# A change to a kernel

A Trainium2 kernel in Tile. Each change is traced through the code before it is run; then its result is given, and at the end why.

## The inputs

From the reference program:

~~~python
D_MODEL = 1024
BATCH = 1
SEQ = 2048
DEPTH = 1
D_MIX = D_MODEL
GDN_HEADS = 4
GDN_DK = 128
GDN_DV = 128
GDN_CHUNK = 64
CONV_K = 4
A_LOG_MIN = 1.0
A_LOG_MAX = 8.0
DIFF_HEADS = 4
DIFF_D = 64
ROPE_THETA = 10000.0
Q_BLOCK = 128
LAMBDA_STD = 0.1
EPS = 1e-6
SUBLN_EPS = 1e-5
GDN_QK = GDN_HEADS * GDN_DK
GDN_V = GDN_HEADS * GDN_DV
DIFF_QK = DIFF_HEADS * 2 * DIFF_D
DIFF_V = DIFF_HEADS * 2 * DIFF_D
SPLIT_SIZES = (GDN_QK, GDN_QK, GDN_V, GDN_V, GDN_HEADS, GDN_HEADS,
               DIFF_QK, DIFF_QK, DIFF_V, DIFF_V)
D_IN_PROJ = sum(SPLIT_SIZES)
CONV_CH = 2 * GDN_QK + GDN_V
kernel_name = "hybrid_gdn_diffattn_parallel_heads"
_drawn_inputs = setup_inputs
def setup_inputs(seed: int = 0) -> dict:
    key = jax.random.key(seed)
    ks = jax.random.split(key, 16)
    nrm = lambda k, shape, std: jax.random.normal(k, shape, jnp.float32) * std
    return {
        "x": jax.random.normal(ks[0], (BATCH, SEQ, D_MODEL), jnp.float32),
        "w_norm": 1.0 + nrm(ks[1], (DEPTH, D_MODEL), 0.02),
        "w_in": nrm(ks[2], (DEPTH, D_MODEL, D_IN_PROJ), D_MODEL ** -0.5),
        "conv_w": nrm(ks[3], (DEPTH, CONV_K, CONV_CH), CONV_K ** -0.5),
        "a_log": jnp.log(jax.random.uniform(ks[4], (DEPTH, GDN_HEADS), jnp.float32, A_LOG_MIN, A_LOG_MAX)),
        "dt_bias": nrm(ks[5], (DEPTH, GDN_HEADS), 0.1),
        "gdn_norm_w": 1.0 + nrm(ks[6], (DEPTH, GDN_DV), 0.02),
        "q_norm_w": 1.0 + nrm(ks[7], (DEPTH, DIFF_D), 0.02),
        "k_norm_w": 1.0 + nrm(ks[8], (DEPTH, DIFF_D), 0.02),
        "lambda_q1": nrm(ks[9], (DEPTH, DIFF_D), LAMBDA_STD),
        "lambda_k1": nrm(ks[10], (DEPTH, DIFF_D), LAMBDA_STD),
        "lambda_q2": nrm(ks[11], (DEPTH, DIFF_D), LAMBDA_STD),
        "lambda_k2": nrm(ks[12], (DEPTH, DIFF_D), LAMBDA_STD),
        "subln_w": 1.0 + nrm(ks[13], (DEPTH, 2 * DIFF_D), 0.02),
        "w_out": nrm(ks[14], (DEPTH, D_MIX, D_MODEL), D_MIX ** -0.5),
    }
def setup_inputs(seed=0):
    import zlib
    import numpy as np
    out = dict(_drawn_inputs(seed))
    spreads = {}
    factors = {'w_norm': 2.973,
     'dt_bias': 8.0,
     'gdn_norm_w': 27.946,
     'q_norm_w': 8.0,
     'k_norm_w': 8.0,
     'lambda_q1': 28.092,
     'lambda_k1': 42.113,
     'lambda_k2': 26.976,
     'subln_w': 34.266,
     'lambda_q2': 8.0}
    for name, (base, spread) in spreads.items():
        noise = np.random.default_rng([zlib.crc32(name.encode()), seed]).standard_normal(out[name].shape)
        drawn = base * np.exp(spread * noise) if base else spread * noise
        out[name] = __import__('jax').numpy.asarray(drawn.astype(out[name].dtype))
    for name, factor in factors.items():
        out[name] = (out[name] * factor).astype(out[name].dtype)
    return out
~~~

## The kernel

This version passes the check below. Parts that the changes do not touch are left out, as marked.

~~~python
import math
from contextlib import ExitStack
import concourse.bass as bass
import concourse.tile as tile
from concourse import mybir
from concourse._compat import with_exitstack
F32 = mybir.dt.float32
F32R = mybir.dt.float32r
BF16 = mybir.dt.bfloat16
AF = mybir.ActivationFunctionType
ALU = mybir.AluOpType
AX = mybir.AxisListType
PSUM = bass.MemoryType.PSUM
DRAM = bass.MemoryType.DRAM
P = 128
S = 2048
D = 1024
KT = D // P
H = 4
EPS = 1e-6
SUBLN_EPS = 1e-5
FLT_MAX = 3.4028234e38
LAM_INIT = 0.8 - 0.6 * math.exp(-0.3 * 0)
COL_QA, COL_KA, COL_VA, COL_ZA, COL_BA = 0, 512, 1024, 1536, 2048
COL_QB, COL_KB, COL_VB, COL_ZB = 2056, 2568, 3080, 3592
HALF = 1024
TB = 512
NC = S // P
class Flow:
    class Engine:
        def __init__(self, flow, engine, name):
            self.flow, self.engine, self.name = flow, engine, name
        def __getattr__(self, op):
            call = getattr(self.engine, op)
            def emit(*args, **kw):
# ... lines 36 to 58 left out
                fl.lock = self.name == "POOL" or self.name == "DVE" and (
                    two or fast and out.space != PSUM and "accum_out" not in kw)
                reads = [a.name for a in (src, *(kw.get(k) for k in ("in1", "scalar", "scalar1", "scale", "bias")))
                         if hasattr(a, "name")]
                fl.op(self.name, ns, reads)
                fl.lock = False
                fl.wrote = out.name
                return call(*args, **kw)
            return emit
    def __init__(self, nc):
        self.nc = nc
        self.free = {"PE": 0.0, "ACT": 0.0, "DVE": 0.0, "POOL": 0.0, "SP": 0.0, "DMA": 0.0}
        self.busy = {e: 0.0 for e in self.free}
        self.scalar = self.Engine(self, nc.scalar, "ACT")
        self.vector = self.Engine(self, nc.vector, "DVE")
        self.gpsimd = self.Engine(self, nc.gpsimd, "POOL")
        self.streams, self.rings = [], {}
        self.tables, self.table = {AF.Silu: 0, AF.Exp: 1, AF.Ln: 2}, None
        self.wrote = None
        self.end, self.t, self.last = 0.0, 0.0, None
        self.slack, self.dmas, self.under = 0, [], 0.0
        self.mode = (128, 128)
        self.lock, self.locks = False, {"DVE": [], "POOL": []}
    @staticmethod
    def signal(a, b):
        if a is None:
            return 0
        if a == b:
            return {"DVE": 130, "ACT": 150, "POOL": 100}.get(a, 0)
        return 280 if b == "PE" else 200 if a == "PE" else 80 if a == "POOL" else 160
    def after(self, b):
        return self.end + self.signal(self.last, b)
    def op(self, engine, ns, reads=()):
        if engine != self.last:
            self.t = self.after(engine)
            self.last = engine
        elif self.wrote in reads:
            self.t = max(self.t, self.after(engine))
        s = max(self.free[engine], self.t)
        if self.lock:
            for a, b in self.locks["POOL" if engine == "DVE" else "DVE"]:
                if a <= s < b:
                    s = b
# ... lines 102 to 105 left out
    def mm(self, out, lhsT, rhs, **kw):
        n = math.prod(rhs.shape[1:])
        rows, parts = {F32: (2, 2)}.get(lhsT.dtype, (1, 1))
        share = 0.5 if lhsT.dtype == F32R and lhsT.shape[0] == 64 else 1
        mode = tuple(128 if d > 64 else 64 if d > 32 else 32 for d in (lhsT.shape[0], lhsT.shape[-1]))
        if mode != self.mode:
            self.op("PE", 93)
            self.mode = mode
        ns = rows * n / 2.4 + (4 if parts > 1 else 11 if n < 512 else 16)
        self.passes(parts, max(ns * share, 52), (lhsT.shape[-1] / 1.2 + 2) * share)
        return self.nc.tensor.matmul(out=out, lhsT=lhsT, rhs=rhs, **kw)
    def passes(self, parts, ns, load):
        self.op("PE", max(0, load - self.under) + (parts - 1) * max(ns, load) + ns)
        self.under = ns
    def tr(self, out, in_, identity):
        if self.mode != (128, 128):
            self.op("PE", 93)
            self.mode = (128, 128)
        self.passes(1, 110, 109)
        return self.nc.tensor.transpose(out=out, in_=in_, identity=identity)
    def dma(self, out, in_, run=1024, by="SP", **kw):
        if by == "SP":
            if len(self.dmas) > 7:
                self.free["SP"] = max(self.free["SP"], self.dmas[-8])
            self.op("SP", 475)
        else:
            self.op(by, 60)
            self.end += 415
        s = max(self.free["DMA"], self.end + 650)
        self.free["DMA"] = s + 4 * math.prod(out.shape) / 250 * (2 if run < 512 else 1)
        (self.nc.sync if by == "SP" else self.nc.scalar).dma_start(out=out, in_=in_, **kw)
        if by == "SP":
            self.dmas.append(self.free["DMA"] + 1200)
        return self.free["DMA"] + 1200
    def ring(self, name, n, t=0.0):
        self.rings[name] = [t] * n
    def release(self, name):
        self.rings[name].append(self.after("PE"))
    def pick(self, **cost):
        return min(cost, key=lambda e: max(self.free[e], self.after(e)) + cost[e])
    def on(self, name):
        return {"ACT": self.scalar, "DVE": self.vector, "POOL": self.gpsimd}[name]
    def add(self, gen, priority):
        self.streams.append([priority, 0.0, gen, "PE", None, None])
    def step(self, s, start):
        self.end, self.t, self.last, self.wrote = start, start, None, None
        self.stream = s
        ring, held = s[5], False
        if ring is not None:
            held = ring[0] == "+"
            ring = ring.lstrip("+")
            q = self.rings[ring]
            q.remove(min(q))
        for y in s[2]:
            engine, wait, cond, s[5] = y if len(y) == 4 else (*y, None)
            s[3], s[4] = engine, cond
            if wait is None:
                wait = self.signal(self.last, engine)
            s[1] = wait if callable(wait) else max(start, self.end + wait)
            break
        else:
            self.streams.remove(s)
        if ring is not None and not held:
            self.release(ring)
    def run(self):
        for s in list(self.streams):
            self.step(s, 0.0)
        while self.streams:
            best = None
            for s in self.streams:
                if s[4] is not None and not s[4]():
                    continue
                start = s[1]() if callable(s[1]) else s[1]
                if s[3] == "PE":
                    start += self.slack
                start = max(start, self.free[s[3]])
                if s[5] is not None:
                    q = self.rings.get(s[5].lstrip("+"))
                    if not q:
                        continue
                    start = max(start, min(q))
                key = (round(start / 100), s[0])
                if best is None or key < best[0]:
                    best = (key, s, start)
            assert best is not None, "no piece can go on"
            self.step(best[1], best[2])
@with_exitstack
def hybrid_kernel(ctx: ExitStack, tc: tile.TileContext, x, w_norm, w_in, conv_w, a_log, dt_bias,
                  gdn_norm_w, q_norm_w, k_norm_w, lambda_q1, lambda_k1, lambda_q2, lambda_k2,
                  subln_w, w_out, c_ident, c_le_blk, c_gt, c_mask, c_cos, c_sin, c_eye32, out):
    nc = tc.nc
    x = x[0]
    out = out[0]
    w_in = w_in[0]
    w_out = w_out[0]
    const = ctx.enter_context(tc.tile_pool(name="const", bufs=1))
    dram = ctx.enter_context(tc.tile_pool(name="dram", bufs=1, space=DRAM))
    def r(ap):
        return ap.bitcast(F32R)
    def f(ap):
        return ap.bitcast(F32)
    gdx = [dram.tile([4, P, H, 4, P], F32, name=f"gdx{i}") for i in range(4)]
    l_s = [dram.tile([8, P, H, 192], F32, name=f"l_s{i}") for i in range(2)]
    d_s = [dram.tile([P, 2, 1024], F32, name=f"d_s{i}") for i in range(2)]
    qk_s = [[dram.tile([P, 2, S], F32, name=f"qk{i}_{h}") for h in range(H)] for i in range(2)]
    v_s = [[dram.tile([S, 2 * P], F32, name=f"v{i}_{j}") for j in range(2)] for i in range(2)]
    za_s = dram.tile([S, 512], F32, name="za_s")
    zb_s = [dram.tile([P, S], F32, name=f"zb_s{h}") for h in range(H)]
    o_s = dram.tile([P, 2 * H, S], F32, name="o_s")
    part = dram.tile([S, D], F32, name="part")
    hx_s = [[dram.tile([P, KT, TB], F32, name=f"hx{i}_{j}") for j in range(2)] for i in range(2)]
    fl = Flow(nc)
    mm, tr, dma = fl.mm, fl.tr, fl.dma
    act, dve, pool = fl.scalar, fl.vector, fl.gpsimd
    PE, AC, DV, PO, SP = (("PE", None, None), ("ACT", None, None), ("DVE", None, None), ("POOL", None, None),
                          ("SP", None, None))
    NOW = -5000
    ident = const.tile([P, P], F32, name="ident")
    mhalf = const.tile([P, 1], F32, name="mhalf")
    nc.vector.memset(mhalf, -0.5)
    phalf = const.tile([P, 1], F32, name="phalf")
    nc.vector.memset(phalf, 0.5)
    hist = const.tile([P, 12, 3], F32, name="hist")
    nc.vector.memset(hist, 0.0)
    le_blk = const.tile([P, P + 4], F32, name="le_blk")
    le, blk = le_blk[:, :P], le_blk[:, P:]
    gt = const.tile([P, P], F32R, name="gt")
    cw = const.tile([P, 4, 12], F32, name="cw")
    gnw = const.tile([P, P], F32, name="gnw")
    sub = const.tile([P, 1], F32, name="sub")
    dtb = const.tile([P, H], F32, name="dtb")
    alog = const.tile([P, H], F32, name="alog")
    lams = const.tile([P, 2], F32, name="lams")
    wqk = const.tile([P, 2, 64], F32, name="wqk")
    wng = const.tile([P, 2, 64], F32, name="wng")
    ab = const.tile([P, NC, 8], F32, name="ab")
    lsc = const.tile([P, 2], F32, name="lsc")
    lrec = [const.tile([P, 2, 2], F32, name=f"lrec{i}") for i in range(2)]
    eps_s = const.tile([P, 1], F32, name="eps_s")
    thr = const.tile([P, 1], F32, name="thr")
    names = ("beta", "eg", "neg_eg", "egr", "egl", "ghi", "glo", "sv", "iv")
    stat = [{n: const.tile([P, H, 8], F32, name=f"{n}{i}") for n in names} for i in range(2)]
    tmp = [const.tile([P, H, 8], F32, name=f"tmp{i}") for i in range(3)]
    le_ = const.tile([P, 2], F32, name="le_")
    negl = const.tile([P, 1], F32, name="negl")
    sg = const.tile([P, 1], F32, name="sg")
    ea = const.tile([P, H], F32, name="ea")
    c_done = [0]
    T_C = 9000
    pl, pr_ = ExitStack(), ExitStack()
    def tp_(stack, name, side, bufs=1, **kw):
        return stack.enter_context(tc.tile_pool(name=name, bufs=bufs, side=side, reuse_waits="tile", **kw))
    wk = tp_(pl, "wk", "left")
    wp = tp_(pl, "wp", "left", 2)
    hn = tp_(pl, "hn", "left", 2)
    ps_i = tp_(pl, "ps_i", "left", 3, space=PSUM)
    ps_x = tp_(pl, "ps_x", "left", 2, space=PSUM)
    ga = tp_(pr_, "ga", "right")
# ... lines 264 to 266 left out
    def bcast(src):
        return src[0:1, :].to_broadcast([P, src.shape[1]])
    def consts():
        yield "SP", T_C, None
        dma(out=gnw, in_=bcast(gdn_norm_w))
        c_done[0] = 1
        t0 = ga.tile([P, 1024], F32, name="fsX", tag="fsX")
# ... lines 274 to 281 left out
        tp = ps_g.tile([P, P], F32, name="psg")
        tr(out=tp[:, :48], in_=ct[:48], identity=ident[:48, :48])
        yield DV
        dve.tensor_copy(out=cw.rearrange("p i c -> p (i c)"), in_=tp[:, :48])
        c_done[0] = 2
        for o, i in todo:
            yield "SP", NOW, lambda: n_xl[0] >= XC
            t_c = dma(out=o, in_=i)
        yield SP
        fl.op("SP", 475)
        nc.sync.dma_start(out=sub, in_=subln_w[0].rearrange("(p o) -> p o", o=1), allow_slow_non_contiguous=True)
        yield "DVE", (lambda: t_c + 2000), None
        dve.tensor_copy(out=gt, in_=gt_)
# ... lines 295 to 301 left out
    GA, GD_, GQ, GV, GZ = range(5)
# ... lines 303 to 307 left out
    passes = [(0, g_za[::-1] + g_gd), (1, g_za[::-1] + g_gd + g_at + g_zb), (0, g_at + g_zb)]
    groups = [(ip, half, kind, arg) for ip, (half, gs) in enumerate(passes) for kind, arg in gs]
    def cols(kind, arg):
        if kind == GA:
            return [(COL_ZA + 256 * arg, 256)] + ([(COL_BA, 8)] if arg == 0 else [])
        if kind == GD_:
            return [((COL_QA, COL_KA, COL_VA)[c] + h * P, P) for c, h in arg]
        if kind == GQ:
            return [(COL_QB + arg * P, P), (COL_KB + arg * P, P)]
        return [((COL_VB if kind == GV else COL_ZB) + 256 * arg, 256)]
    NW, NX5, NXB, NTI, NLR = 264, 3, 2, 5, 4
    W = {}
    w_done = [0]
    HX = {}
    x_ready = [{} for _ in range(6)]
    x_used = [0] * 6
    t_wr, t_wd = [0.0, 0.0], [0.0] * len(groups)
    def w_stream():
        for gi, (ip, half, kind, arg) in enumerate(groups):
            rng = cols(kind, arg)
            n = sum(c for _, c in rng)
            if gi == 1:
                fl.stream[0] = 2
            wrs = []
            for kh in range(2):
                yield "SP", (lambda: t_wr[kh]), lambda: n_xl[0] >= (1 + kh, XW)[gi] if gi < 2 else True
                wr = wk.tile([P, 4, NW], F32, name="wr", bufs=2)
                o = 0
                for c0, c in rng:
                    t = dma(out=wr[:, :, o:o + c],
                            in_=w_in[kh * 512:(kh + 1) * 512, c0:c0 + c].rearrange("(k p) c -> p k c", p=P))
                    o += c
                wrs.append((wr, t))
            wh = wl = None
            for kh in range(2):
                wr, t = wrs[kh]
                k4 = slice(kh * 4, kh * 4 + 4)
                yield "SP", NOW, lambda: w_done[0] > gi - 2
                t = max(t, t_wd[gi - 2] if gi > 1 else 0)
                e = min(("ACT", 96 + 3.3 * n), ("DVE", 69 + 2.1 * n), key=lambda a: max(fl.free[a[0]], t) + a[1])[0]
                yield e, (lambda: t), None
                if kh == 0:
                    wh = wp.tile([P, KT, NW], F32R, name="wh")
                    wl = wp.tile([P, KT, NW], F32R, name="wl")
                if e == "ACT":
                    act.activation(wh[:, k4, :n], wr[:, :, :n], AF.Copy)
                else:
                    dve.tensor_copy(out=wh[:, k4, :n], in_=wr[:, :, :n])
                e = WL[gi * 2 + kh] if gi < 2 else fl.pick(DVE=4.2 * n, POOL=8.5 * n)
                yield e, None, None
                fl.on(e).tensor_tensor(out=wl[:, k4, :n], in0=wr[:, :, :n], in1=f(wh[:, k4, :n]), op=ALU.subtract)
                t_wr[kh] = fl.after("SP")
                W[gi] = (wh, wl, *W.get(gi, ())[2:], fl.after("PE"))
    t_xu = [0.0] * 6
    XW = 8
    XC = 8
    WL = ("DVE", "DVE", "DVE", "DVE")
    PX = (2, 0)
    live5, t_5, t_wn, n_xl = [0], [0.0], [], [0]
    wnb = []
    xq, x_buf = {}, [(0.0, "wk")] * NXB
    t_row = []
    wrow = ga.tile([1, D], F32, name="wrow", tag="fsX")
    one = ga.tile([1, P], F32, name="one", tag="qk_a", bufs=2)
    nc.vector.memset(one, 1.0)
    def w_rows():
        for i in range(2):
            yield "PE", (lambda: t_row[0]), lambda: len(t_row) > 0, "+G"
            ps = ps_g.tile([P, TB], F32, name="psg")
            mm(out=ps, lhsT=one, rhs=wrow[:, i * TB:(i + 1) * TB], start=True, stop=True)
            yield DV
            wnb.append(wk.tile([P, TB], F32, name="wnb", tag=f"t1_{i}"))
            dve.tensor_copy(out=wnb[i], in_=ps)
            fl.release("G")
            t_wn.append(fl.after("DVE"))
    def x_load():
        for n in range(16):
            def best():
                b = x_buf + ([(t_5[0], "ga")] if live5[0] < NX5 else [])
                return min(b) if b else None
            yield "SP", (lambda: best()[0]), lambda: best() if n < 8 or w_done[0] >= 3 else None
            bf = best()
            if bf[1] == "wk":
                x_buf.remove(bf)
                xt = wk.tile([P, D], F32, name="xt", bufs=NXB)
            else:
                live5[0] += 1
                xt = ga.tile([P, D], F32, name="x5", bufs=NX5)
            n_xl[0] += 1
            t_x = []
            for hs in ([slice(0, TB), slice(TB, D)] if n == 0 else [slice(0, D)]):
                t_x.append(dma(out=xt[:, hs], in_=x[n * P:(n + 1) * P, hs]))
            xq[n] = (xt, t_x[0], bf[1])
            if n == 0:
                t_row.append(dma(out=wrow, in_=w_norm))
                dma(out=ident, in_=c_ident)
    xs = {}
    def warm():
        z = ga.tile([P, TB], BF16, name="fsT", tag="fsT")
        nc.gpsimd.memset(z, 0.0)
        zw.append(z)
        ps = ps_g.tile([P, TB], F32, name="psg")
        for _ in range(N_WARM):
            nc.tensor.matmul(out=ps, lhsT=z[:, :P], rhs=z, start=True, stop=True)
    def warm2():
        yield "PE", NOW, lambda: n_xt[0] > 1, "G"
        ps = ps_g.tile([P, TB], F32, name="psg")
        for _ in range(12):
            fl.op("PE", 215)
            nc.tensor.matmul(out=ps, lhsT=zw[0][:, :P], rhs=zw[0], start=True, stop=True)
    N_WARM = 14
    zw = []
    def x_scale(par, of):
        for n in range(par, 16, of):
# ... lines 422 to 425 left out
            junk = ps_g.tile([P, TB], F32, name="psg") if early else ps_x.tile([P, TB], F32, name="tp")
            ssq = wk.tile([P, 2], F32, name=f"ssqx{par}")
# ... lines 428 to 433 left out
            rs = wk.tile([P, 1], F32, name=f"rsx{par}")
            pool.tensor_scalar(out=rs, in0=ssq[:, 0:1], scalar1=ssq[:, 1:2], scalar2=EPS, op0=ALU.add, op1=ALU.add)
            pool.tensor_tensor(out=rs, in0=rs, in1=mhalf, op=ALU.pow)
            t_r, t_s = fl.after("DVE"), []
            for i in range(2):
                yield "DVE", (lambda: max(t_r, t_wn[i])), lambda: len(t_wn) > i
                hs = slice(i * TB, (i + 1) * TB)
                dve.scalar_tensor_tensor(out=xt[:, hs], in0=xt[:, hs], scalar=rs, in1=wnb[i], op0=ALU.mult,
                                         op1=ALU.mult)
                t_s.append(fl.after("PE"))
                xs[n] = (xt, t_s, kind)
    n_xs, n_xt = [0], [0]
    def x_split(par, of):
        for n in range(par, 32, of):
            inst, t, kh = n // 8, n // 2 % 4, n % 2
            yield ("PE", (lambda: max(xs[n // 2][1][n % 2], t_xu[inst - 2] if inst > 1 else 0, t_hx[inst - 2] if inst > 1 else 0)),
                   (lambda: n // 2 in xs and len(xs[n // 2][1]) > n % 2 and n_xt[0] == n and (inst < 2 or x_used[inst - 2])), "+X")
            n_xt[0] += 1
            xt, _, kind = xs[n // 2]
            if inst not in HX:
                HX[inst] = (hn.tile([P, KT, TB], F32R, name="hh"), hn.tile([P, KT, TB], F32R, name="hl"))
            hh, hl = HX[inst]
            tp = ps_x.tile([P, 4, P], F32, name="tp")
            for k in range(4):
                tr(out=tp[:, k], in_=xt[:, (kh * 4 + k) * P:(kh * 4 + k + 1) * P], identity=ident)
            if kh and kind == "wk":
                x_buf.append((fl.after("SP"), kind))
            elif kh:
                live5[0] -= 1
                t_5[0] = max(t_5[0], fl.end)
            tk = (slice(None), slice(kh * 4, kh * 4 + 4), slice(t * P, (t + 1) * P))
            yield AC
            act.activation(hh[tk], tp, AF.Copy)
            yield DV
            dve.tensor_tensor(out=hl[tk], in0=tp, in1=f(hh[tk]), op=ALU.subtract)
            fl.release("X")
            x_ready[inst][t] = max(x_ready[inst].get(t, 0), fl.after("PE"))
            if kh:
                xs.pop(n // 2)
                x_done.add((inst, t))
    x_done = set()
    def hx_store():
        for i in range(2):
            yield "SP", (lambda: max(x_ready[i].values())), lambda: all((i, t) in x_done for t in range(4))
            for kh in range(2):
                for j in range(2):
                    yield "SP", NOW, lambda: w_done[0] >= HXW + 3 * (4 * i + 2 * kh + j) // 4
                    t_hx[i] = dma(out=hx_s[i][j][:, kh * 4:kh * 4 + 4], in_=f(HX[i][j][:, kh * 4:kh * 4 + 4]))
    t_hx = [0.0] * 2
    HXW = 2
    x_late = [0.0] * 6
    def hx_load():
        for i in range(2):
            yield "SP", (lambda: max(t_xu[i + 2], t_hx[i])), lambda: x_used[i + 2]
            hx = (hn.tile([P, KT, TB], F32, name="hh"), hn.tile([P, KT, TB], F32, name="hl"))
            HX[i + 4] = tuple(r(h[:, :, :]) for h in hx)
            for kh in range(2):
                for j in range(2):
                    yield "SP", NOW, None
                    t = dma(out=hx[j][:, kh * 4:kh * 4 + 4], in_=hx_s[i][j][:, kh * 4:kh * 4 + 4])
                if kh == 0:
                    x_ready[i + 4] = {n: t for n in range(4)}
                x_late[i + 4] = t
            x_done.update((i + 4, n) for n in range(4))
    epi = []
    def in_jobs():
        jobs = []
        for gi, (ip, half, kind, arg) in enumerate(groups):
            for tb in range(2):
                if kind == GA and (arg == 0 or gi == 0):
                    js = [[t] for t in range(4)]
                elif kind in (GA, GQ, GV):
                    js = [[2 * t, 2 * t + 1] for t in range(2)]
                else:
                    js = [c for c in range(2)]
                jobs += [(gi, tb, what) for what in js]
        last = [gi for gi in range(len(groups) - 1) if groups[gi + 1][0] != groups[gi][0]] if SWAP else []
        return sorted(jobs, key=lambda a: (a[0], 0) if a[0] not in last and a[0] + 1 not in last else
                      (a[0] + (a[0] + 1 in last) - 1, a[1]))
    SWAP = True
    def in_proj():
        KS = 2
        jobs = in_jobs()
        g_end = {gi: n for n, (gi, _, _) in enumerate(jobs)}
        x_end = {groups[gi][0] * 2 + tb: n for n, (gi, tb, _) in enumerate(jobs)}
        for ji, (gi, tb, what) in enumerate(jobs):
            ip, half, kind, arg = groups[gi]
            inst = ip * 2 + tb
            tok_major = isinstance(what, list)
            need = what if tok_major else range(4)
            yield ("PE", (lambda: max(W[gi][2], *(x_ready[inst][t] for t in need))),
                   (lambda: gi in W and all((inst, t) in x_done for t in need)), "+I")
            ps = ps_i.tile([P, 512], F32, name="psi")
            wh, wl = W[gi][:2]
            hh, hl = HX[inst]
            n = NW if kind == GA and arg == 0 else 256
            first = True
            for it, t in enumerate(what if tok_major else [what]):
                for k0 in range(0, KT, KS):
                    if not first:
                        if k0 == KT // 2:
                            yield "PE", (lambda: max(x_late[inst], W[gi][3])), lambda: len(W[gi]) == 4
                        else:
                            yield "PE", NOW, None
                    first = False
                    for k in range(k0, k0 + KS):
                        st, sp = k == 0, k == KT - 1
                        if tok_major:
                            o = ps[:, it * 256:it * 256 + n]
                            ts_ = slice(t * P, (t + 1) * P)
                            mm(out=o, lhsT=hh[:, k, ts_], rhs=wh[:, k, :n], start=st, stop=False)
                            mm(out=o, lhsT=hh[:, k, ts_], rhs=wl[:, k, :n], start=False, stop=False)
                            mm(out=o, lhsT=hl[:, k, ts_], rhs=wh[:, k, :n], start=False, stop=sp)
                        else:
                            cs_ = slice(t * P, (t + 1) * P)
                            mm(out=ps, lhsT=wh[:, k, cs_], rhs=hh[:, k], start=st, stop=False)
                            mm(out=ps, lhsT=wh[:, k, cs_], rhs=hl[:, k], start=False, stop=False)
                            mm(out=ps, lhsT=wl[:, k, cs_], rhs=hh[:, k], start=False, stop=sp)
            epi.append((ps, ip, half, tb, kind, arg, what, fl.end))
            if x_end[inst] == ji:
                x_used[inst] = 1
                t_xu[inst] = fl.end
            if g_end[gi] == ji:
                w_done[0] = gi + 1
                t_wd[gi] = fl.after("ACT")
    n_epi = [0]
    n_conv, t_conv = [[0] * H for _ in range(3)], [[0.0] * H for _ in range(3)]
# ... lines 561 to 565 left out
    NJ = len(in_jobs())
    def epilogue(par, of):
        t_f = 0.0
        for n in range(par, NJ, of):
            yield "ACT", -5000, lambda: len(epi) > n
            ps, ip, half, tb, kind, arg, what, t_end = epi[n]
            epi[n] = None
            t0 = half * 8 + tb * 4
            ts_ = slice(t0 * P, (t0 + 4) * P)
            raw = lambda shape, dt=F32: wk.tile(shape, dt, name=f"raw{par}")
            acc = lambda shape, dt=F32: wk.tile(shape, dt, name=f"acc{par}")
            yield "ACT", (lambda: max(t_end + 200, t_f)), lambda: (c_done[0] > (kind == GD_) + 2 * (kind in (GQ, GZ))
                                                                     and (kind != GQ or ip in tabs))
            if kind == GA:
                nt = len(what)
                tt = t0 + what[0]
                zt = acc([P, 2 * nt, P])
                act.activation(zt.rearrange("p a b -> p (a b)"), ps[:, :256 * nt], AF.Silu)
                t_z = fl.end
                if arg == 0:
                    yield "DVE", NOW, None
                    dve.tensor_copy(out=ab[:, tt, :], in_=ps[:, 256:264])
                    n_ab[half] += 1
                fl.release("I")
                yield "POOL", (lambda: t_z + 160), None
                pool.tensor_tensor(out=zt, in0=zt, in1=gnw[:, None, :].to_broadcast([P, 2 * nt, P]), op=ALU.mult)
                yield "SP", None, None
                t_f = dma(out=za_s[tt * P:(tt + nt) * P, 256 * arg:256 * (arg + 1)].rearrange("(t p) c -> p t c", p=P),
                    in_=zt.rearrange("p (t a) b -> p t (a b)", t=nt))
                n_za[half][arg] += nt
            elif kind == GD_:
# ... lines 597 to 599 left out
                ac = acc([P, TB])
                act.activation(rw[:, 3:], ps, AF.Copy)
                yield AC
                act.activation(ac, ps, AF.Copy, scale=cw[:, 3, ci:ci + 1])
                fl.release("I")
                yield "DVE", None, lambda: n_hist[ci] == half * 2 + tb
# ... lines 606 to 608 left out
                for j in range(3):
                    if j:
                        yield DV
                    dve.scalar_tensor_tensor(out=ac, in0=rw[:, j:j + TB], scalar=cw[:, j, ci:ci + 1], in1=ac,
                                             op0=ALU.mult, op1=ALU.add)
# ... lines 614 to 618 left out
            elif kind == GQ:
# ... lines 620 to 624 left out
                t1 = wk.tile([P, 2, 2, 2, 64], F32, name=f"t1_{par}")
                s1 = acc([P, 2, 2, 2, 64])
                t_q = fl.after("DVE")
                yield "DVE", NOW, None
                pv = ps.rearrange("p (t a m d) -> p t a m d", t=2, a=2, m=2)
                tcv = tabC[:, tl_:tl_ + 2, :, None, :].to_broadcast([P, 2, 2, 2, 64])
                tsv = tabS[:, tl_:tl_ + 2, :, None, :].to_broadcast([P, 2, 2, 2, 64])
                dve.tensor_tensor(out=t1, in0=pv, in1=tcv, op=ALU.mult)
                yield DV
                dve.tensor_tensor(out=s1[..., 0:32], in0=pv[..., 32:64], in1=tsv[..., 0:32], op=ALU.mult)
                dve.tensor_tensor(out=s1[..., 32:64], in0=pv[..., 0:32], in1=tsv[..., 32:64], op=ALU.mult)
                fl.release("I")
                t_s = fl.after("POOL")
                yield "DVE", (lambda: t_q), None
                rq = wk.tile([P, 8], F32, name=f"rqx{par}")
                dve.tensor_reduce(out=rq, in_=sq, axis=AX.X, op=ALU.add)
                t_q = fl.after("POOL")
                yield "POOL", (lambda: t_s), None
                pool.tensor_tensor(out=t1, in0=t1, in1=s1, op=ALU.add)
                yield "POOL", (lambda: t_q), None
                pool.tensor_scalar(out=rq, in0=rq, scalar1=1.0 / 64, scalar2=EPS, op0=ALU.mult, op1=ALU.add)
                pool.tensor_tensor(out=rq, in0=rq, in1=mhalf.to_broadcast([P, 8]), op=ALU.pow)
                yield PO
                t1v = t1.rearrange("p t a m d -> p (t a m) d")
                pool.tensor_tensor(out=t1v, in0=t1v, in1=rq[:, :, None].to_broadcast([P, 8, 64]), op=ALU.mult)
                yield "PE", None, None, "+X"
                tp = ps_x.tile([P, 2, 2, P], F32, name="tp")
# ... lines 652 to 658 left out
                yield AC
                act.activation(r(th), tpv, AF.Copy)
                yield DV
                dve.tensor_tensor(out=r(tl), in0=tpv, in1=th, op=ALU.subtract)
                fl.release("X")
                yield "SP", None, None
                ts_ = slice((t0 + what[0]) * P, (t0 + what[0] + 2) * P)
                for i, tv in enumerate((th, tl)):
                    t_f = dma(out=qk_s[i][h][:, :, ts_], in_=tv)
# ... lines 668 to 690 left out
    def tables():
        for ip, half in ((1, 1), (2, 0)):
            yield "SP", (lambda: t_tab[0]), lambda: c_done[0] == 3 and ((3, 3) in x_done if ip == 1 else n_q[1] == 16)
            cs = wk.tile([P, 2, 8, 32], F32, name="cs", tag="t1_0")
# ... lines 695 to 697 left out
            tabC = wk.tile([P, 8, 2, 64], F32, name="tabC", tag="xt", bufs=NXB)
            tabS = wk.tile([P, 8, 2, 64], F32, name="tabS", tag="xt", bufs=NXB)
# ... lines 700 to 707 left out
    def scalars():
# ... lines 709 to 723 left out
        for half in range(2):
# ... lines 725 to 748 left out
            ps = ps_g.tile([P, 3, 32], F32, name="psg")
# ... lines 750 to 766 left out
    def gdn_decay():
        for n, (sg_, qd, h) in enumerate(a_blocks):
# ... lines 769 to 771 left out
            gm = ga.tile([P, 2, 4, P], F32, name="fsX", tag="fsX")
# ... lines 773 to 777 left out
            pe = ps_g.tile([P, 4, P], F32, name="psg")
# ... lines 779 to 784 left out
            ee = ga.tile([P, 4, P], F32, name="ee", bufs=2)
# ... lines 786 to 792 left out
    def gdn_a(par):
        pr2 = slice(par * 2, par * 2 + 2)
        for n, (sg_, qd, h) in enumerate(a_blocks):
# ... lines 796 to 799 left out
            ql = ga.tile([P, 2, 2, P], F32, name="qk_a", bufs=2)
# ... lines 801 to 803 left out
            qh = ga.tile([P, 2, 2, P], F32R, name="qk_h", bufs=2)
# ... lines 805 to 809 left out
            pk = ps_g.tile([P, 2, 2, P], F32, name="psg")
# ... lines 811 to 822 left out
            AL = ga.tile([P, 2, 320], F32, name="AL", bufs=2)
            L, R, A = AL[:, :, :P], AL[:, :, P:192], AL[:, :, 192:]
            ssk = ga.tile([P, 2], F32, name=f"ssk{par}")
            sn = ga.tile([P, 2], F32, name=f"sn{par}")
# ... lines 827 to 855 left out
    def gdn_fs():
        for sg_ in range(2):
            yield "SP", (lambda: t_a[sg_]), lambda: n_a[sg_] == 4 * H
            X = ga.tile([P, 32, 32], F32, name="fsX", tag="fsX")
            T = ga.tile([P, 32, 32], F32, name="fsT", tag="fsT")
            Wf = ga.tile([P, 256], F32, name="fsW", tag="AL", bufs=2)
# ... lines 862 to 881 left out
    def gdn_comp():
        for ib in range(4):
            for hp in range(2):
                yield "SP", (lambda: t_fs[ib // 2]), lambda: n_fs[0] > ib // 2 and n_T[0] >= 8 * ib - 1 + hp
                comp[hp] = ga.tile([P, 2, 4, 2, 32], F32, name=f"comp{hp}")
                for h in range(2 * hp, 2 * hp + 2):
                    for a in range(4):
                        r0 = h * 32 + a * 8 + ib % 2 * 4
                        t_comp[hp] = dma(out=comp[hp][a * 32:(a + 1) * 32, h % 2].rearrange("p c t i -> p (c t) i"),
                                         in_=d_s[ib // 2][r0:r0 + 4].rearrange("c t (j i) -> j (c t) i", i=32), run=32)
                    yield "SP", NOW, None
                n_comp[hp] += 1
    def gdn_load():
        for c in range(NC):
            for hp in range(2):
                yield "SP", (lambda: max(t_a[c // 8], t_5[0])), (lambda: live5[0] < NX5 and n_a[c // 8] == 4 * H
                                                    and min(n_conv[2]) > c // 4)
                t = ga.tile([P, 2, 4, P], F32, name="x5", bufs=NX5)
                live5[0] += 1
                t_x = dma(out=t.rearrange("p h s t -> p (h s t)"),
                          in_=gdx[c // 4][c % 4, :, 2 * hp:2 * hp + 2].rearrange("p h s t -> p (h s t)"))
                x5t[hp, c] = (t, t_x)
    def gdn_b():
        for c, hp in units_b:
            sg_, c8 = c // 8, c % 8
            st = stat[sg_]
            if c not in ssq_t:
                ssq_t[c] = ga.tile([P, 4], F32, name="ssq", bufs=3)
            ssq = ssq_t[c]
            for hh in range(2):
# ... lines 912 to 915 left out
                if hh == 0:
                    kv = ga.tile([P, 2, 2, P], F32, name=f"kv{hp}")
                pk = ps_g.tile([P, 3, P], F32, name="psg")
# ... lines 919 to 931 left out
    LR, live_l, t_l = {}, [0], [0.0]
    Tt, n_T = {}, [0]
    def gdn_load_l():
        for c, hp in units_b:
            yield "SP", (lambda: max(t_a[c // 8], t_l[0])), lambda: live_l[0] < NLR and n_a[c // 8] == 4 * H
            live_l[0] += 1
            t = ga.tile([P, 2, P], F32, name="lr", bufs=NLR)
            LR[hp, c] = (t, dma(out=t, in_=l_s[c // 8][c % 8, :, 2 * hp:2 * hp + 2, 64:192]))
    def gdn_inv():
        yield "POOL", NOW, lambda: n_fs[0] > 0
        z1 = ga.tile([P, 2, 2, 32], F32, name="z1")
        z2 = ga.tile([P, 2, 64], F32, name="z2")
        Tns = [ga.tile([P, 2, 64], F32, name=f"Tn{i}") for i in range(2)]
# ... lines 945 to 948 left out
        for k in range(-1, len(units_b) + 2):
            ua, ub, ud, ue = (unit(k + 1 - i) for i in range(4))
            if ub is not None:
# ... lines 952 to 954 left out
                T = Tt[hp, c] = ga.tile([P, 2, P], F32, name="Ti", bufs=NTI)
# ... lines 956 to 966 left out
            ps = ps_g.tile([P, 2, 224], F32, name="psg")
# ... lines 968 to 1017 left out
    def gdn_scan(h):
        St, t_S = None, 0.0
        hp, hh = h // 2, h % 2
        for c in range(NC):
            st, c8 = stat[c // 8], c % 8
            sc = lambda n: st[n][:, h, c8:c8 + 1]
            if St is not None:
                yield "PE", (lambda: t_S), (lambda: (hp, c) in prep), "+G"
                x5, kv = prep[hp, c]
                p4_ = ps_g.tile([P, P], F32, name="psg")
# ... lines 1028 to 1030 left out
                rr = ga.tile([P, P], F32, name=f"rr{h}")
# ... lines 1032 to 1043 left out
            p5_ = ps_g.tile([P, P], F32, name="psg")
            mm(out=p5_, lhsT=T, rhs=rr, start=True, stop=True)
            yield AC
            vh = ga.tile([P, P], F32, name=f"vh{h}")
# ... lines 1048 to 1051 left out
            if c < NC - 1:
                yield "PE", None, None, "+G"
                p7_ = ps_g.tile([P, P], F32, name="psg")
                mm(out=p7_, lhsT=kd, rhs=vh, start=True, stop=True)
                Sn = ga.tile([P, P], F32, name=f"S{h}", bufs=2)
# ... lines 1057 to 1065 left out
            if c not in og_t:
                og_t[c] = ga.tile([P, H, P], F32, name="og")
                sso_t[c] = ga.tile([P, H], F32, name="sso", bufs=2)
            o = og_t[c][:, h]
            p6_ = ps_g.tile([P, 2, P], F32, name="psg")
# ... lines 1071 to 1074 left out
            else:
# ... lines 1076 to 1079 left out
                o1 = ga.tile([P, P], F32, name="o1")
# ... lines 1081 to 1096 left out
    def gdn_out():
        for c in range(NC):
            tok = slice(c * P, (c + 1) * P)
            yield "SP", (lambda: t_out[0]), lambda: n_za[c // 8][0] == 8 and n_za[c // 8][1] == 8
            zt = ga.tile([P, H, P], F32, name="zt", tag="zt")
# ... lines 1102 to 1104 left out
            rs = ga.tile([P, H], F32, name="rs")
# ... lines 1106 to 1118 left out
            po = ps_g.tile([P, H, P], F32, name="psg")
# ... lines 1120 to 1122 left out
            ot = ga.tile([P, H, P], F32, name="ot_b", tag="zt")
# ... lines 1124 to 1129 left out
    B = {}
    def gdn_end():
# ... lines 1132 to 1135 left out
        t = B["pw"].tile([P, TB], F32, name="wr2", bufs=2)[:, :P]
        t_m = dma(out=t, in_=c_mask)
        for n, dt in (("mask", BF16), ("ident", BF16), ("ones", F32)):
            B[n] = B["pw"].tile([P, P], dt, name=f"{n}_b")
# ... lines 1140 to 1156 left out
        fl.tables = {}
        fl.slack = SL1
    SL0, SL1 = 300, 200
    fl.slack = SL0
    NTH = 4
    WAYS = ("AAP", "PAP",)
    EW = (1.1, 1.0, 1.4)
    CB = 2048
    expd = {}
    PR = (4, 3, 1, 0, 2, 1, 0, 0, 6, 3)
    NS = (3, 2, 2, 3)
    LIM = {"T": 2, "O": 1, "P": 2}
    banks = {k: 0 for k in LIM}
    def bank(k):
        banks[k] += 1
        return B["ps"].tile([P, TB], F32, name="psb")
    def unbank(k):
        banks[k] -= 1
        fl.release("B")
    NP0, NP1, NK, NV, NQ = 5, 3, 5, 4, 2
    CW, NPS = 2 * TB, 2
    live = [0, 0]
    ptiles, tasks, sums = {}, {}, {}
    KK, QQ, VV, TT = {}, {}, {}, {}
# ... lines 1181 to 1186 left out
    def kv_due(half, h, c):
        return 16 * half + 4 * h + max(0, 2 * c - 4 * half)
    def k_load():
        for n, (half, h, c) in enumerate(kv_chunks):
            yield "SP", (lambda: t_kq[0]), lambda: "kv" in B and n - k_free[0] < NK and u_now[0] >= kv_due(half, h, c) - 3
            ts_ = slice(c * TB, (c + 1) * TB)
            t = B["kv"].tile([P, 2, TB], F32, name="kk", bufs=NK)
            for i in range(2):
                t_k = dma(out=t[:, i], in_=qk_s[i][h][:, 1, ts_])
            KK[half, h, c] = (t, t_k)
    def q_load():
        for u, (h, b) in enumerate(units):
            yield "SP", (lambda: t_kq[0]), lambda: "const" in B and u - q_free[0] < NQ and n_qk[h] == 8
            t = B["pw"].tile([P, 2, 256], F32, name="QQ", bufs=NQ)
            qs = slice(b * 256, (b + 1) * 256)
            for i in range(2):
                t_q = dma(out=t[:, i], in_=qk_s[i][h][:, 0, qs])
            QQ[h, b] = (t, t_q)
    def v_load():
        for n, (half, h, c) in enumerate(kv_chunks):
            yield "SP", (lambda: t_vf[0]), lambda: "kv" in B and n - v_free[0] < NV and u_now[0] >= kv_due(half, h, c) - 2
            ts_ = slice(c * TB, (c + 1) * TB)
            V = []
            for i in range(2):
                t = B["kv"].tile([P, 4, P], F32, name=f"v{i}", bufs=NV)
                t_v = dma(out=t, in_=v_s[i][h // 2][ts_, (h % 2) * P:(h % 2 + 1) * P]
                          .rearrange("(t p) d -> p t d", p=P))
                V.append(t)
            VV[half, h, c] = (V, t_v)
    jobs = [(u, ti, c) for u, (h, b) in enumerate(units) for ti in range(2) for c in range(0, (2 * b + ti) // 4 + 1, 2)]
    n_job = [0]
    def att_scores(par, of):
        for n in range(par, len(jobs), of):
# ... lines 1220 to 1237 left out
            for c in cs_:
                w = min(TB, (qi + 1) * P - c * TB)
                k = KK[half, h, c][0]
                ps = B["ps_s"].tile([P, 2, TB], F32, name="pss")
# ... lines 1242 to 1250 left out
            if c0 == 0:
                for m in range(2):
                    live[m] += 1
                    tasks[i_t, m] = [at.tile([P, 8], F32, name=f"nm{m}", bufs=(NP0, NP1)[m]),
                                     at.tile([P, S], F32, name=f"p{m}", bufs=(NP0, NP1)[m]), 0, 0.0]
                sums[i_t] = at.tile([P, 2], F32, name="sm", bufs=NP1 + 1)
# ... lines 1257 to 1289 left out
    def way_cost(way, w):
        return {"ADd": (190 + .84 * w, 130 + 1.04 * w, 0), "PDd": (0, 130 + 1.04 * w, 150 + 1.66 * w),
                "DDd": (0, 260 + 1.56 * w, 0), "ADP": (190 + .84 * w, 130 + .52 * w, 150 + 2.1 * w),
                "PDP": (0, 130 + .52 * w, 300 + 3.76 * w), "DDP": (0, 260 + 1.04 * w, 150 + 2.1 * w),
                "AAP": (380 + 1.67 * w, 0, 150 + 2.1 * w), "PAP": (190 + .84 * w, 0, 300 + 3.76 * w)}[way]
    def att_combine(par, of):
        for n in range(par, H * NC, of):
# ... lines 1297 to 1300 left out
            sc = at.tile([P, 2], F32, name=f"sc{par}")
# ... lines 1302 to 1338 left out
    def att_tr(par, of):
        for n in range(par, len(steps), of):
            h, b, kp = steps[n]
            yield "PE", (lambda: max(ptiles[h, 2 * b + i][1] for i in range(2))), (
                lambda: n_step[0] == n and live_t[0] < NTH and banks["T"] < LIM["T"]
                and all((h, 2 * b + i) in ptiles for i in range(2))), "+B"
# ... lines 1345 to 1347 left out
            PP = [ptiles[h, 2 * b + i][0] for i in range(2)]
# ... lines 1349 to 1359 left out
            th = at.tile([P, 2, 256], F32R, name="th2", bufs=NTH)
            tl = at.tile([P, 2, 256], F32R, name="tl2", bufs=NTH)
# ... lines 1362 to 1371 left out
    def att_mm():
        for h, b in units:
            for kp in range(b + 1):
# ... lines 1375 to 1378 left out
                V = VV[b // 4, h, kp // 2][0]
# ... lines 1380 to 1395 left out
    def att_norm():
        for n in range(H * 8):
# ... lines 1398 to 1401 left out
            zb = at.tile([P, 256], F32, name="zb", bufs=2)
# ... lines 1403 to 1406 left out
            sq = at.tile([P, 256], F32, name="sq2")
# ... lines 1408 to 1430 left out
    def out_weights():
        for g, n2 in [(g, n2) for g in range(2) for n2 in range(2)]:
            yield "SP", (lambda: t_oh[n2]), lambda: "const" in B and n_oh[n2] == 16 * g
            at = B["pw"]
            woh = at.tile([P, 4, TB], F32R, name=f"woh{n2}")
            wol = at.tile([P, 4, TB], F32R, name=f"wol{n2}")
            ns = slice(n2 * TB, (n2 + 1) * TB)
            for k in range(4):
                yield "SP", (lambda: t_w2[k % 2]), None
                wr = at.tile([P, TB], F32, name="wr2", bufs=2)
# ... lines 1441 to 1447 left out
    NO, NX, OLP = 3, 3, 8
    OO = {}
    XR = {}
    t_om, t_xs = [0.0] * 32, [0.0] * 32
    def out_load():
        for n in range(32):
# ... lines 1454 to 1460 left out
            of_ = at.tile([P, 4, P], F32, name="of", bufs=2)
            t_o = dma(out=of_, in_=o_s[:, g * 4:g * 4 + 4, tok])
            yield "ACT", (lambda: t_o), None
            oh = at.tile([P, 4, P], F32R, name="oh", bufs=NO)
            ol = at.tile([P, 4, P], F32R, name="ol", bufs=NO)
# ... lines 1466 to 1469 left out
    def out_x():
        for n in range(32):
            g, t = n // 16, n % 16
            yield "SP", (lambda: t_xs[n - NX] if n >= NX else 0), (
                lambda: "at" in B and n_part[0] > n - NX and n < n_omm[0] + NX)
            xr = B["at"].tile([P, D], F32, name="xr", bufs=NX)
            XR[n] = (xr, dma(out=xr, in_=(part if g else x)[t * P:(t + 1) * P, :]))
# ... lines 1477 to 1521 left out
    NE, NXP = 3, 3
# ... lines 1523 to 1547 left out
_INS = ['x', 'w_norm', 'w_in', 'conv_w', 'a_log', 'dt_bias', 'gdn_norm_w', 'q_norm_w', 'k_norm_w',
        'lambda_q1', 'lambda_k1', 'lambda_q2', 'lambda_k2', 'subln_w', 'w_out']
_OUTS = [((1, 2048, 1024), 'float32')]
# ... lines 1551 to 1564 left out
def kernel(**inputs):
# ... lines 1566 to 1572 left out
    for name, a in [(n, _np.ascontiguousarray(inputs[n])) for n in _INS] + _constants(_np):
        arrays[f"in_{name}_dram"] = a
        args.append(nc.dram_tensor(f"in_{name}_dram", a.shape, _mybir.dt.from_np(a.dtype), kind="ExternalInput").ap())
    for i, (shape, dtype) in enumerate(_OUTS):
        dt = _mybir.dt.from_np(_np.dtype(dtype))
        args.append(nc.dram_tensor(f"out_{i}_dram", shape, dt, kind="ExternalOutput").ap())
# ... lines 1579 to 1584 left out
~~~

## The check

Each version is built for the chip and then run in the instruction-level simulator with its race detector on. The run must end, and the outputs must be finite and agree with the reference within bounds. A version can fail by a data race, a semaphore race, a deadlock, NaN or inf, wrong values, a read of memory that it has not written, or a refusal by the build. The simulator fills memory that was never written with NaN and refuses most reads of bytes that still belong to an earlier tile. Tile gives a tile its slot at its first write; tiles of one tag take their slots in the order in which the code first writes them, while other ready work may be reordered; a deadlock over slots is found when the kernel is built.

## Change 1, to the kernel above

~~~diff
--- before.py
+++ after.py
@@ -213,7 +213,7 @@
     zb_s = [dram.tile([P, S], F32, name=f"zb_s{h}") for h in range(H)]
     o_s = dram.tile([P, 2 * H, S], F32, name="o_s")
     part = dram.tile([S, D], F32, name="part")
-    hx_s = [[dram.tile([P, KT, TB], F32, name=f"hx{i}_{j}") for j in range(2)] for i in range(2)]
+    hx_s = [dram.tile([P, KT, TB], F32, name=f"hx{i}") for i in range(2)]
     fl = Flow(nc)
     mm, tr, dma = fl.mm, fl.tr, fl.dma
     act, dve, pool = fl.scalar, fl.vector, fl.gpsimd
@@ -474,26 +474,40 @@
     x_done = set()
     def hx_store():
         for i in range(2):
-            yield "SP", (lambda: max(x_ready[i].values())), lambda: all((i, t) in x_done for t in range(4))
-            for kh in range(2):
-                for j in range(2):
-                    yield "SP", NOW, lambda: w_done[0] >= HXW + 3 * (4 * i + 2 * kh + j) // 4
-                    t_hx[i] = dma(out=hx_s[i][j][:, kh * 4:kh * 4 + 4], in_=f(HX[i][j][:, kh * 4:kh * 4 + 4]))
+            for k in range(0, KT, 2):
+                yield "POOL", (lambda: max(*x_ready[i].values(), t_5[0])), (
+                    lambda: all((i, t) in x_done for t in range(4)) and live5[0] < NX5 and n_xl[0] == 16
+                    and w_done[0] >= HXW + 3 * (4 * i + k // 2) // 4)
+                live5[0] += 1
+                t = ga.tile([P, 2, TB], F32, name="x5", bufs=NX5)
+                pool.tensor_tensor(out=t, in0=f(HX[i][0][:, k:k + 2]), in1=f(HX[i][1][:, k:k + 2]), op=ALU.add)
+                yield SP
+                t_hx[i] = dma(out=hx_s[i][:, k:k + 2], in_=t)
+                live5[0] -= 1
+                t_5[0] = max(t_5[0], t_hx[i])
     t_hx = [0.0] * 2
     HXW = 2
     x_late = [0.0] * 6
     def hx_load():
         for i in range(2):
             yield "SP", (lambda: max(t_xu[i + 2], t_hx[i])), lambda: x_used[i + 2]
-            hx = (hn.tile([P, KT, TB], F32, name="hh"), hn.tile([P, KT, TB], F32, name="hl"))
-            HX[i + 4] = tuple(r(h[:, :, :]) for h in hx)
+            hh = hn.tile([P, KT, TB], F32R, name="hh")
+            hx = hn.tile([P, KT, TB], F32, name="hl")
+            t_l = []
             for kh in range(2):
-                for j in range(2):
+                if kh:
                     yield "SP", NOW, None
-                    t = dma(out=hx[j][:, kh * 4:kh * 4 + 4], in_=hx_s[i][j][:, kh * 4:kh * 4 + 4])
+                t_l.append(dma(out=hx[:, kh * 4:kh * 4 + 4], in_=hx_s[i][:, kh * 4:kh * 4 + 4]))
+            for kh in range(2):
+                k4 = slice(kh * 4, kh * 4 + 4)
+                yield "ACT", (lambda: t_l[kh]), None
+                act.activation(hh[:, k4], hx[:, k4], AF.Copy)
+                yield DV
+                dve.tensor_tensor(out=r(hx[:, k4]), in0=hx[:, k4], in1=f(hh[:, k4]), op=ALU.subtract)
                 if kh == 0:
-                    x_ready[i + 4] = {n: t for n in range(4)}
-                x_late[i + 4] = t
+                    x_ready[i + 4] = {n: fl.after("PE") for n in range(4)}
+                x_late[i + 4] = fl.after("PE")
+            HX[i + 4] = hh, r(hx[:, :, :])
             x_done.update((i + 4, n) for n in range(4))
     epi = []
     def in_jobs():
~~~

### Trace

1. Hunks in order.
 - `hx_s` changes from four DRAM tiles to two of `[P, KT, TB]`, one per instance.
 - `hx_store` now takes four `x5` tiles per instance (`ga`, 3 slots, shared with `x_load` and `gdn_load`). POOL adds hi and lo into each, and one SP DMA stores it. The new conditions are `live5[0] < NX5` and `n_xl[0] == 16`.
 - `hx_load` loads the sum into an `hl` tile, copies it on ACT into an `hh` tile, and subtracts in place on DVE. `HX[i + 4]` is set after both halves.

2. Shapes and engines. The staging tile is `[P, 2, TB]`, 1024 fp32, the same 4 KiB per partition as the `x5` tile `[P, D]`. Both POOL operands lie in SBUF, which that engine may read. The DRAM slices `hx_s[i][:, k:k + 2]` for k = 0, 2, 4, 6 cover all 8 k-tiles. The loads `kh * 4:kh * 4 + 4` cover the same 8. Space does not grow, and every DRAM byte has a writer.

3. Values. The old split is hh = rounded x and hl = x - hh, rounded again. Their fp32 sum restores x to about the precision of the two parts. The reload splits it again with `AF.Copy` into an F32R tile and a subtract into `r(hx[:, k4])`. This is the form used in `x_split`. No wrong value arises here.

4. In-place subtract. `out=r(hx[:, k4])` and `in0=hx[:, k4]` are exactly the same elements. ACT reads `hx[:, k4]` before DVE overwrites it, an ordering between engines for which Tile creates the semaphore. The two inputs start at partition 0, so no quadrant question arises. Reading `HX[i + 4]` before it is set is also excluded: `in_proj` waits for `(inst, t) in x_done`, which is updated after the assignment. Closed.

5. When may the first store be emitted? It needs `n_xl[0] == 16`, so `x_load` must have emitted all 16 loads. `x_load` has `NXB` = 2 `xt` buffers and `NX5` = 3 `x5` buffers, five in all. Tiles 0 to 7 belong to instances 0 and 1 (`inst = n // 8`, tile `n // 2`), and their splits have no `x_used` condition, so they recycle. From tile 8 on (`w_done[0] >= 3`), tiles 8, 9, 10, 11, 12 fill all five buffers. Load 13 needs a buffer given back at `if kh`, by the split of tile 8, which is n = 17.

6. What does that split need? n = 16 and 17 are instance 2, so `inst < 2 or x_used[inst - 2]` needs `x_used[0]`. These splits execute `HX[inst] = (hn.tile(...), hn.tile(...))` and write `hh[tk]` by ACT. Loads 13, 14 and 15 need three returned buffers, so splits of tiles 8, 9 and 10 are emitted before `n_xl[0]` can be 16. The first POOL read of `HX[0]` therefore always comes after the first writes of `HX[2]` in the code's emitted order.

7. The `hn` slots. `hn` has bufs 2. `HX[0]` and `HX[1]` hold both slots of `hh` and of `hl`. The first write of `HX[2]` needs one released. A tile is released after all its accessors, and those of `HX[0]` now include `pool.tensor_tensor(out=t, in0=f(HX[i][0][:, k:k + 2]), ...)`. Could `HX[2]` take the slot of `HX[1]` instead? No: the store for i = 1 comes after the store for i = 0 in the same generator, so `HX[1]` is held longer still.

8. Did the old code have this order? Its conditions were `w_done[0] >= 2, 2, 3, 4` for i = 0 and 5, 5, 6, 7 for i = 1, with no test on `n_xl`. Assuming the two za groups and six conv groups that 12 channels in pairs give, pass 0 has 8 groups (`g_gd` itself is left out). The `SWAP` order makes `x_used[0]` true near `w_done` = 6, past threshold 4. The old stores needed no staging slot either. The guard that kept them ahead of `HX[2]` is gone for i = 0.

9. A late emission alone need not lock, since a POOL add that is ready may still go ahead of a blocked ACT write. Is the POOL add ready? It writes `t`, tag `x5`, whose first write follows those of all `x5` tiles emitted earlier. When `t` is created, `live5[0] < 3` means at most two x tiles live in `x5`, and at most two are in `xt`. Of the eight tiles 8 to 15, at least four have had their splits emitted: 8, 9, 10, 11.

10. How far can those splits run without `HX[2]`? Each half uses `tp = ps_x.tile([P, 4, P])`, with ps_x at 2 slots. Tile 8 kh 0 and kh 1 take both. Tile 9 kh 0 needs the first `tp` released, that is, `act.activation(hh[tk], tp, AF.Copy)` and the DVE subtract into `HX[2]`, both blocked. So only tile 8 can physically leave its buffer, and tiles 9, 10, 11 stay.

11. Could `t` take the slot that tile 8 frees? If tile 8 was in `x5`, load 13 is normally the one that takes it, being first in need and picking `min(b)`. Then `t` needs another `x5` tile of number 9 or above to be released. If tile 8 was in `xt`, the slot for `t` also comes from tile 9 or above. Only an unusual pick, with load 13 emitted late and loads 13, 14 and 15 all taking `xt`, would leave tile 8's slot to `t`.

12. The cycle: ACT write of `HX[2]` waits for release of `HX[0]`; that waits for the POOL add; that waits for an `x5` slot; that waits for transposes of a tile ≥ 9; those wait for a `ps_x` slot; that waits for the ACT write of `HX[2]`. `Flow.run` does not notice, because `t_hx[inst - 2]` is used only as a start time (0.0 before the store), not as a condition.

13. Remaining places. `hx_load` waits on `x_used[i + 2]`, and its `hh` and `hl` tiles follow `HX[2]` in tag order. Emission of the store before that load rests again only on `t_hx` as a time, but the lock is met earlier. `gdn_load` shares `live5`; it needs `n_a[...] == 4 * H`, much later. The `junk` tile of `x_scale` can add `ps_x` use, which only tightens step 10.

14. Weighing. Arithmetic, shapes and operand rules hold. The fault is the `n_xl[0] == 16` condition, which puts the last reads of `HX[0]` behind the splits that need its slot, with the staging tile queued behind those splits. The forecast is a slot deadlock found at the build; the doubt left is the odd buffer pick of step 11.

Verdict before the run: it deadlocks (chance of passing: 6 in 100).

### Result

The version deadlocked.

~~~text
DeadlockException: Deadlock detected!
Tile hh_2006 (needed by I-2029, InstActivation from kernel.py::66) is waiting for a slot of tag 'hh' (without tag= or offset=, a tile's tag is its name) of pool 'hn' (bufs=2); all of that tag's slots are held by hh_215, hh_426.
Tile tp_2048 (needed by I-2049, InstMatmult from kernel.py::125) is waiting for a slot of tag 'tp' (without tag= or offset=, a tile's tag is its name) of pool 'ps_x' (bufs=2); all of that tag's slots are held by tp_2008, tp_2015.
Tile xt_2073 (needed by I-2074, InstDMACopy from kernel.py::136) is waiting for a slot of tag 'xt' (without tag= or offset=, a tile's tag is its name) of pool 'wk' (bufs=2); all of that tag's slots are held by xt_1137, xt_2027.
If the tiles on a line above must be live at the same time, raise bufs= for their tag or give some of them another tag.
  line 1593, in kernel: with _tile.TileContext(nc) as tc:
~~~

## Trying a fix

Steps 6, 7 and 10 found it: hh_2006 (I-2029, ACT) needs a slot from hh_215 or hh_426, likely instances 0 and 1. tp_2048 waits behind tp_2008 and tp_2015, xt_2073 behind xt_1137 and xt_2027. The message names no x5 tile. A repair orders stores before splits and reserves staging.

~~~diff
--- before.py
+++ after.py
@@ -384,5 +384,5 @@
         for n in range(16):
             def best():
-                b = x_buf + ([(t_5[0], "ga")] if live5[0] < NX5 else [])
+                b = x_buf + ([(t_5[0], "ga")] if live5[0] < NX5 - (n > 7 and hx_put[0] < 8) else [])
                 return min(b) if b else None
             yield "SP", (lambda: best()[0]), lambda: best() if n < 8 or w_done[0] >= 3 else None
@@ -448,5 +448,6 @@
             inst, t, kh = n // 8, n // 2 % 4, n % 2
             yield ("PE", (lambda: max(xs[n // 2][1][n % 2], t_xu[inst - 2] if inst > 1 else 0, t_hx[inst - 2] if inst > 1 else 0)),
-                   (lambda: n // 2 in xs and len(xs[n // 2][1]) > n % 2 and n_xt[0] == n and (inst < 2 or x_used[inst - 2])), "+X")
+                   (lambda: n // 2 in xs and len(xs[n // 2][1]) > n % 2 and n_xt[0] == n
+                    and (inst < 2 or x_used[inst - 2] and hx_put[0] >= 4 * (inst - 1))), "+X")
             n_xt[0] += 1
             xt, _, kind = xs[n // 2]
@@ -477,5 +478,5 @@
             for k in range(0, KT, 2):
                 yield "POOL", (lambda: max(*x_ready[i].values(), t_5[0])), (
-                    lambda: all((i, t) in x_done for t in range(4)) and live5[0] < NX5 and n_xl[0] == 16
+                    lambda: all((i, t) in x_done for t in range(4)) and live5[0] < NX5
                     and w_done[0] >= HXW + 3 * (4 * i + k // 2) // 4)
                 live5[0] += 1
@@ -486,5 +487,7 @@
                 live5[0] -= 1
                 t_5[0] = max(t_5[0], t_hx[i])
+                hx_put[0] += 1
     t_hx = [0.0] * 2
+    hx_put = [0]
     HXW = 2
     x_late = [0.0] * 6
@@ -909,5 +912,5 @@
         for c in range(NC):
             for hp in range(2):
-                yield "SP", (lambda: max(t_a[c // 8], t_5[0])), (lambda: live5[0] < NX5 and n_a[c // 8] == 4 * H
+                yield "SP", (lambda: max(t_a[c // 8], t_5[0])), (lambda: live5[0] < NX5 and hx_put[0] > 7 and n_a[c // 8] == 4 * H
                                                     and min(n_conv[2]) > c // 4)
                 t = ga.tile([P, 2, 4, P], F32, name="x5", bufs=NX5)
~~~

Instance 2 splits now follow four stores, instance 3 splits all eight. Loads from tile 8 on leave one of the three x5 slots to staging, and gdn_load waits for all stores, so every slot is taken only after its former users are emitted. The hx_load reads also follow their stores. No space grows. The new conditions could stall Flow.run if a left-out line ties group progress to later loads, and the twice-split values are untested, but both risks look small. Chance of passing: 86 in 100.

The patched version passed the check.

The run confirms that the patched order builds and checks clean; on a chip it was not run. The patch cures the fault for the check and keeps the summed store. It gives up the third `x5` slot for loads from tile 8 on, and some freedom of the splits and of `gdn_load`, until stores are emitted. The `gdn_load` wait was not tested alone. The patch orders the stores before the splits and reserves a staging slot in one run, so the run does not show whether either would do alone.

## Why change 1 failed

The deciding rule is that Tile frees a slot only after all accessors of its tile; the message shows both `hh` slots still held. With `n_xl[0] == 16`, the last reads of `HX[0]` were emitted after writers of `HX[2]`. That order alone need not lock, since a POOL add that is ready may still go ahead of the blocked ACT write. By the printed code the adds were not ready, because their staging tile follows the `x5` tiles of `x_load` in tag order; the message does not show that wait. Before the change the stores went by DMA straight from `HX`, with no staging tile and no `n_xl` test, and that protected these lines.

On a chip. The build stops while the instructions are being ordered, so no program exists and nothing reaches a chip.

On a chip. The build stops while the instructions are being ordered, so no program exists and nothing reaches a chip.

The trace in hindsight. The forecast of a slot deadlock was right. Steps 5 to 7 decided it, and step 10 predicted the stuck tp slots. Step 8's number holds under its assumption: with 8 groups in pass 0, the sort pairs `gi` 6 and 7, so instance 0 ends when `w_done[0]` is 6, past threshold 4. Step 12's x5 link is not confirmed, since the message names hh, tp and xt tiles only. The result settles step 11's doubt about an odd buffer pick: it did not save the build. Step 13's remark on `t_hx` no longer matters in the patched version: `hx_load` waits for `x_used[i + 2]`, which needs splits that now wait for the stores.

To carry over. When a change puts a staging tile and a new emission condition before the last read of a double-buffered tile, check whether meeting that condition already requires emitting writers of that tile's next occupant, and whether the staging slot is shared with work stuck behind them.
